# A change to a kernel

A Trainium2 kernel in raw Bass. Each change is traced through the code before it is run; then its result is given, and at the end why.

## The inputs

From the reference program:

~~~python
D_MODEL = 1024
BATCH = 1
SEQ = 256
DEPTH = 2
GRID_W = 64
CTX_LEN = 256
N_MIXERS = 4
ALPHA = (2 * DEPTH) ** 0.25
BETA = (8 * DEPTH) ** -0.25
LN_EPS = 1e-5
SHORT_CONV = 3
MOD_CHUNKS = 6
HY_ORDER = 2
HY_BANDS = 8
HY_EMB = 1 + 2 * HY_BANDS
HY_FILTER_W = 64
HY_TARGET = 1e-2
HY_FAST = 0.3
HY_SLOW = 1.5
RW_HEAD = 64
RW_HEADS = D_MODEL // RW_HEAD
RW_DECAY_LORA = 64
RW_AAA_LORA = 64
RW_GATE_LORA = 160
RW_GN_EPS = 64e-5
SSD_INNER = 2 * D_MODEL
SSD_HEAD = 64
SSD_HEADS = SSD_INNER // SSD_HEAD
SSD_STATE = 128
SSD_GROUPS = 4
SSD_CHUNK = 64
GDN_HEAD = 128
GDN_QK_HEADS = D_MODEL // GDN_HEAD
GDN_V_HEADS = 2 * GDN_QK_HEADS
GDN_CHUNK = 64
FFN_DENSE = 2816
N_EXPERTS = 8
TOP_K = 2
FFN_EXPERT = 3584
F32 = jnp.float32
kernel_name = 'hybrid_hyena_rwkv7_ssd_gdn_moe_trunk'
~~~

The reference program's inputs, by name, type and shape:

~~~text
x: float32 [1, 256, 1024]
c: float32 [1, 1024]
ctx: float32 [1, 256, 1024]
c_ctx: float32 [1024]
mod_w: float32 [2, 1024, 6144]
mod_b: float32 [2, 6144]
ln_g: float32 [2, 2, 1024]
ln_b: float32 [2, 2, 1024]
hy_w_in: float32 [1024, 3072]
hy_b_in: float32 [3072]
hy_conv_w: float32 [3, 3072]
hy_conv_b: float32 [3072]
hy_f_w1: float32 [17, 64]
hy_f_b1: float32 [64]
hy_f_w2: float32 [64, 64]
hy_f_b2: float32 [64]
hy_f_freq: float32 [2, 64]
hy_f_w3: float32 [64, 4096]
hy_decay: float32 [4, 1024]
hy_skip: float32 [2, 1024]
hy_w_out: float32 [1024, 1024]
hy_b_out: float32 [1024]
rw_mu: float32 [6, 1024]
rw_w_rkv: float32 [3, 1024, 1024]
rw_w0: float32 [2, 1024]
rw_w1: float32 [2, 1024, 64]
rw_w2: float32 [2, 64, 1024]
rw_a0: float32 [2, 1024]
rw_a1: float32 [2, 1024, 64]
rw_a2: float32 [2, 64, 1024]
rw_g1: float32 [1024, 160]
rw_g2: float32 [160, 1024]
rw_k_k: float32 [1024]
rw_k_a: float32 [1024]
rw_r_k: float32 [16, 64]
rw_lnx_g: float32 [1024]
rw_lnx_b: float32 [1024]
rw_w_out: float32 [1024, 1024]
ssd_w_in: float32 [1024, 5184]
ssd_conv_w: float32 [3, 3072]
ssd_conv_b: float32 [3072]
ssd_dt_bias: float32 [2, 32]
ssd_A_log: float32 [2, 32]
ssd_d_skip: float32 [32]
ssd_norm_g: float32 [2048]
ssd_w_out: float32 [2048, 1024]
gdn_w_in: float32 [1024, 6208]
gdn_conv_w: float32 [3, 4096]
gdn_dt_bias: float32 [2, 16]
gdn_A_log: float32 [2, 16]
gdn_norm_g: float32 [128]
gdn_w_out: float32 [2048, 1024]
ffn_w13: float32 [1, 1024, 5632]
ffn_w2: float32 [1, 2816, 1024]
moe_router: float32 [1, 1024, 8]
moe_w13: float32 [1, 8, 1024, 7168]
moe_w2: float32 [1, 8, 3584, 1024]
~~~

## The kernel

This version passes the check below. Parts that the changes do not touch are left out, as marked.

~~~python
from contextlib import ExitStack
import math
import numpy as np
import concourse.bass as bass
from concourse import mybir
F32 = mybir.dt.float32
F32R = mybir.dt.float32r
I32 = mybir.dt.int32
U32 = mybir.dt.uint32
ALU = mybir.AluOpType
ACT = mybir.ActivationFunctionType
AXX = mybir.AxisListType.X
P = 128
D = 1024
KT = D // P
# ... lines 16 to 25 left out
FT = FFN // P
C = 64
HN = 64
RW_GN_EPS = 64e-5
DECAY = math.exp(-0.5)
# ... lines 31 to 44 stand in the diff
        [("mod_b0", 48), ("mod_b1", 48)],
        [("ln_g", 32), ("ln_b", 32), ("hy_b_in", 24), ("hy_conv_b", 24)],
        [("hy_conv_w", 72), ("hy_b_out", 8), ("rw_mu", 48)],
# ... lines 48 to 57 left out
def constants():
    f64 = np.float64
    i = np.arange(P)
    ident = np.eye(P)
# ... lines 62 to 103 left out
           st_ready=14, out_y=1, y_copied=1, gn_mean=1, gn_cent=1, gn_sq=1, gn_var=1, gn_std=1, logs=2,
           bonus_in=1, bonus_full=1, pair_done=1, kk_raw=1, rate_used=2)
DVE_LINKS = 34
# ... lines 107 to 129 stand in the diff
    def __init__(self, eng, sem):
        self.eng, self.sem, self.n, self.base, self.off = eng, sem, 0, 0, 0
    def __call__(self, ins):
        self.n += 1
        ins.then_inc(self.sem, 1)
        self.eng.wait_ge(self.sem, self.off + self.base + self.n)
    def enter(self, i, per):
        self.base, self.n, self.per, self.off = self.base + self.n, 0, per, i * per
    def leave(self, count):
        assert self.n == self.per, (self.n, self.per)
        self.base, self.n, self.off = self.base + count * self.per, 0, 0
class Ring:
    def __init__(self, eng, loaded):
        self.eng, self.loaded, self.n, self.it16, self.free = eng, loaded, 0, 0, {}
    def slot_to_load(self, done):
        slot, self.n = self.n % RN, self.n + 1
        if slot in self.free:
            self.eng.wait_ge(*self.free[slot])
        self.free[slot] = done
        return slot
    def loaded_slot(self):
        n, self.n = self.n, self.n + 1
        self.eng.wait_ge(self.loaded[n % RN], self.it16 + 16 * (n // RN + 1))
# ... lines 153 to 167 left out
    def read_loop(self, chunks, body, first=0):
# ... lines 169 to 183 left out
def build(nc, a, out, consts):
    ctx = ExitStack()
    with ctx, nc.allow_non_contiguous_dma(reason="a few short columns"):
        sems = {}
        def sem(name):
            name = IN_GROUP.get(name, (name,))[0]
            if name not in sems:
                sems[name] = ctx.enter_context(nc.semaphore(name))
            return sems[name]
        arena = ctx.enter_context(nc.sbuf_tensor("arena", [P, ARENA], F32))
        bank = [ctx.enter_context(nc.psum_tensor(f"bank{i}", [P, 512], F32)) for i in range(8)]
        at = [0]
        arena_at = nc.sbuf_base - 4 * ARENA
        def split(name, first, *shape, dtype=F32R):
            v = nc.alloc_sbuf_tensor_at(name, [P, int(np.prod(shape))], dtype, offset=arena_at + 4 * first)
            return v[:, :].rearrange("p (a b) -> p a b", b=shape[-1])
        def mark(n=None):
            if n is not None:
                at[0] = n
            return at[0]
        def sb(*shape):
            n = int(np.prod(shape))
            v = arena[:, at[0]:at[0] + n]
            at[0] += n
            assert at[0] <= ARENA, at[0]
            if len(shape) == 2:
                v = v.rearrange("p (a b) -> p a b", b=shape[1])
            if len(shape) == 3:
                v = v.rearrange("p (a b c) -> p a b c", b=shape[1], c=shape[2])
            return v
        common = sb(7 * P + N_EXP)
        expert_no = common[:, 5 * P:5 * P + N_EXP]
        before, slot_no = common[:, 5 * P + N_EXP:6 * P + N_EXP], common[:, 6 * P + N_EXP:]
        ident, meanm, heads1, heads64, ones = (common[:, P * j:P * (j + 1)] for j in range(5))
# ... lines 218 to 224 left out
        ut_at = mark((mark() + 7) // 8 * 8)
        UT = sb(KT, T)
        ring_at = mark()
# ... lines 228 to 268 left out
        WH = [split("ring_high0", table, 2 * KT, P), split("ring_high1", mark(), 2 * KT, P)]
        WL = [split(f"ring_low{s}", ring_at + RS * s, 2 * KT, P) for s in range(RN)]
# ... lines 271 to 319 left out
        rt_w, logit, mx, ixf, comb = sb(KT, N_EXP), sb(2, 8), sb(2, 8), sb(2, 8), sb(2, 8)
        ix = sb(16).bitcast(U32)
        hot, chosen, place = sb(2, 8), sb(2, 8), sb(2, 8)
        slots, shares = sb(2, 2 * N_EXP + 1), sb(2, 2 * N_EXP + 1)
# ... lines 324 to 326 left out
        stat = sb(2, 4)
        diag = [sb(P), sb(P)]
# ... lines 329 to 351 stand in the diff
            tile, first, n = ROWS[name]
            assert j < n
            return vec[:, tile * P + first + j:tile * P + first + j + 1]
# ... lines 355 to 359 left out
        def dcol(name, i):
            tile, first, n = ROWS[name]
# ... lines 362 to 378 left out
        def waiter(eng, i):
            def w(name, c):
                if name in IN_GROUP:
                    _, n, size = IN_GROUP[name]
                    eng.wait_ge(sem(name), i * 2 * size + (c - 1) * size + n + 1)
                else:
                    eng.wait_ge(sem(name), i * PER[name] + c)
            return w
        def settle(eng):
# ... lines 388 to 395 stand in the diff
        block = ctx.enter_context(nc.Block())
        w_loaded = [sem(f"w_loaded{i}") for i in range(RN)]
        up_loaded = [sem(f"up_loaded{i}") for i in range(RN)]
        @block.sync
        def _(sp):
            ld = Ring(sp, w_loaded)
            def load(name, dst, src, n=16):
                sp.dma_start(dst, src).then_inc(sem(name), 16)
            load("ld_common", common, consts[0])
            for name in ROWS:
                tile, first, n = ROWS[name]
                src = {"mod_b0": a["mod_b"][0:1], "mod_b1": a["mod_b"][1:2], "c_ctx": a["c_ctx"],
# ... lines 408 to 433 left out
            w13 = a["ffn_w13"][0].rearrange("(k p) (h n) -> p k h n", p=P, h=2)
            def load13(f, s):
                dst = ring[s].rearrange("p (h k n) -> p h k n", h=2, n=P)
# ... lines 437 to 439 left out
            w2 = a["ffn_w2"][0].rearrange("(c p) n -> p c n", p=P)
# ... lines 441 to 454 left out
            sp.wait_ge(sem("hidden_full"), FT)
            with sp.Fori(0, KT) as i:
                sp.wait_ge(sem("stage_free"), i + 1)
                cols = bass.ds(i * P, P)
                sp.dma_start(wst.rearrange("p j k n -> p (j k) n"), wr[:, :, cols]).then_inc(sem("ld_pair"), 16)
                sp.dma_start(w2s, w2d[:, cols]).then_inc(sem("ld_pair"), 16)
                sp.dma_start(a2s, a2d[:, cols]).then_inc(sem("ld_pair"), 16)
                sp.dma_start(g2a, a["rw_g2"][0:P, cols]).then_inc(sem("ld_pair"), 16)
                sp.dma_start(g2b[0:GATE_LORA - P, :], a["rw_g2"][P:GATE_LORA, cols]).then_inc(sem("ld_pair"), 16)
            sp.wait_ge(sem("stage_free"), KT + 1)
            wo = a["rw_w_out"].rearrange("(k p) n -> p k n", p=P)
            load("ld_out", arena[:, x_at:x_at + low_k * D].rearrange("p (k n) -> p k n", n=D), wo[:, 0:low_k, :])
            load("ld_out", arena[:, wo_at:wo_at + (KT - low_k) * D].rearrange("p (k n) -> p k n", n=D), wo[:, low_k:, :])
            sp.wait_ge(sem("pair_done"), KT + 1)
            load("ld_router", rt_w, a["moe_router"][0].rearrange("(k p) e -> p k e", p=P))
            w13 = a["moe_w13"][0].rearrange("e (k p) n -> p (e k) n", p=P)
            w2 = a["moe_w2"][0].rearrange("e (k p) n -> p (e k) n", p=P)
# ... lines 472 to 492 stand in the diff
            for tt in range(2):
                sp.wait_ge(sem("final"), tt + 1)
                sp.dma_start(out[0, tt * P:(tt + 1) * P, :], OUT[:, tt, :]).then_inc(sem("stored"), 16)
            sp.wait_ge(sem("stored"), 32)
        @block.tensor
        def _(pe):
# ... lines 499 to 533 left out
            for n in range(2):
# ... lines 535 to 559 left out
                for o in range(8):
                    c, f, half = o // 4, o // 2 % 2, o % 2
# ... lines 562 to 591 left out
            pe.wait_ge(sem("u_ready"), 2)
# ... lines 593 to 612 left out
            for n in range(2):
# ... lines 614 to 625 left out
                def forward(g):
                    half, s = g // 2, g % 2
# ... lines 628 to 635 left out
                def inverse(g):
                    half, s = g // 2, g % 2
# ... lines 638 to 661 left out
            pe.wait_ge(sem("u_ready"), 4)
            def hidden(f):
                s = rg.loaded_slot()
                b = 2 * (s % 2)
                pe.wait_ge(up_loaded[s], rg.it16 + 16 * ((rg.n - 1 - ffn_start) // RN + 1))
                pe.wait_ge(sem("hidden_taken"), f + 1)
                pe.wait_ge(sem("ffn_low"), f + 3)
                wh, wl = WH[s % 2], WL[s]
                for h in range(2):
                    for k in range(KT):
                        c, uh, ul = h * KT + k, UH[k // 4][:, k % 4, :], UL[k // 4][:, k % 4, :]
                        pe.matmul(bank[b + h][:, :], wh[:, c, :], uh, start=(k == 0), stop=False)
                        pe.matmul(bank[b + h][:, :], wh[:, c, :], ul, start=False, stop=False)
                        last = pe.matmul(bank[b + h][:, :], wl[:, c, :], uh, start=False, stop=(k == KT - 1))
                last.then_inc(sem("hidden_full"), 1)
            rg.read_loop(FT, hidden)
            pe.wait_ge(sem("hidden_taken"), FT + 2)
            for c in range(FT // 2):
                s = rg.loaded_slot()
                pe.wait_ge(sem("ffn_low"), 2 + FT + 2 * c + 2)
                wh, wl = WH[s % 2], WL[s]
                for g in range(2):
                    for m in range(KT):
                        first, final = c + g == 0, c == FT // 2 - 1 and g == 1
# ... lines 686 to 721 left out
            def pair(i, more):
# ... lines 723 to 751 left out
                for d in range(2):
# ... lines 753 to 760 left out
                    for kind in range(3):
                        for h in range(2):
# ... lines 763 to 767 left out
                            for b in range(NB):
# ... lines 769 to 774 left out
                                else:
                                    src = (Bt, Kt)[b // 2][d]
# ... lines 777 to 893 left out
            project_keys(0, range(KT))
            with pe.Fori(0, KT - 1) as i:
# ... lines 896 to 903 stand in the diff
                if m >= 4:
                    pe.wait_ge(sem("residual_done"), 16 + m - 3)
# ... lines 906 to 915 left out
            pe.wait_ge(sem("u_ready"), 6)
# ... lines 917 to 928 left out
            for tt in range(2):
                for k in range(KT):
# ... lines 931 to 934 left out
                    last = pe.transpose(bank[b][:, (k % 4) * P:(k % 4) * P + P],
                                        UT[:, k, SEQ + tt * P:SEQ + tt * P + P], ident)
# ... lines 937 to 939 left out
            pe.matmul(places[:, 0:8], before, chosen[:, 0, :], start=True, stop=True)
            pe.matmul(places[:, 8:16], ones, chosen[:, 0, :], start=True, stop=False)
# ... lines 942 to 1019 stand in the diff
                act.dma_start(dst, src).then_inc(sem(name), 16)
            load("ld_sine", hw1[0:HY_EMB, :], a["hy_f_w1"])
            load("ld_sine", arena[:, feats_at:table0_end], consts[1][:, feats_at - table:])
            load("ld_sine", hw2[0:HY_W, :], a["hy_f_w2"])
            for j, s in enumerate([a["hy_f_b1"], a["hy_f_b2"], a["hy_f_freq"][0], a["hy_f_freq"][1]]):
# ... lines 1025 to 1040 left out
            act.activation(silu_c[:, :, 1], vec[:, 3 * P + 80:3 * P + 88], ACT.Silu).then_inc(sem("silu_ready"), 1)
# ... lines 1042 to 1044 left out
            for n in range(2):
                for q in range(4):
                    g = 4 * n + q
                    half, tt = q // 2, q % 2
# ... lines 1049 to 1056 left out
                for o in range(8):
                    act.wait_ge(sem("spectrum_full"), 8 * n + o + 1)
                    c, f, half = o // 4, o // 2 % 2, o % 2
# ... lines 1060 to 1110 left out
                act.wait_ge(sem("u_ready"), 3 + g)
                act.copy(UH[g], UT[:, 4 * g:4 * g + 4, :]).then_inc(sem("u_high"), 1)
            def silu(f, j):
# ... lines 1114 to 1132 left out
            with act.Fori(0, KT) as i:
# ... lines 1134 to 1166 left out
                for d in range(2):
# ... lines 1168 to 1195 left out
                    for h in range(2):
                        w("wu_full", 2 * d + h + 1)
                        act.copy(WU[d][h], b4(2 + h)).then_inc(sem("wu_ready"), 1)
                w("out_y", 1)
                act.copy(YF, bank[7][:, 0:SEQ]).then_inc(sem("y_copied"), 1)
# ... lines 1201 to 1205 left out
                act.activation(YS, YS, ACT.Exp, scale=-0.5).then_inc(sem("gn_std"), 1)
            layer_norm(3, 1, 0, SEQ)
            for n in range(6):
                act.wait_ge(sem("row_full"), 4 * n + 4)
                row = (rowG, rowg, rowb)[n // 2]
                act.copy(row[:, (n % 2) * 512:(n % 2) * 512 + 512], bank[ROW_BANKS[n]][:, :]).then_inc(sem("row_taken"), 1)
            act.wait_ge(sem("tok_full"), 1)
            for tt in range(2):
                for h in range(2):
                    act.copy(XTOK[:, tt, h * 512:h * 512 + 512], bank[1 + 2 * tt + h][:, :]).then_inc(sem("tok_taken"), 1)
            act.wait_ge(sem("gap"), 1)
            act.activation(w12[:, :, 1:2], w12[:, :, 0:1], ACT.Exp).then_inc(sem("gap_exp"), 1)
            for tt in range(2):
                for h in range(2):
# ... lines 1220 to 1263 stand in the diff
                    .then_inc(sem("fin_square"), 1)
                act.wait_ge(sem("fin_square"), tt + 1)
                act.activation(stat[:, tt, 2:3], stat[:, tt, 1:2], ACT.Sqrt, bias=eps[:, 0:1], scale=1.0 / D)\
                    .then_inc(sem("fin_std"), 1)
        @block.gpsimd
        def _(pool):
            for n in range(2):
                for q in range(4):
                    g = 4 * n + q
                    half, tt = q // 2, q % 2
# ... lines 1274 to 1277 left out
                    pool.tensor_tensor(kcs[:, 0, tt, cs], pr[0], pr[1], ALU.add).then_inc(sem("pool_taps"), 1)
                    pool.tensor_tensor(kcs[:, 1, tt, cs], pr[0], pr[1], ALU.subtract).then_inc(sem("taps_ready"), 1)
            for g in range(8):
                for f in range(2):
# ... lines 1282 to 1284 left out
                    pool.tensor_tensor(Y[:, g % 2, f, :], pr[0], pr[1], ALU.subtract).then_inc(sem("pool_re"), 1)
# ... lines 1286 to 1310 left out
        def _(dve):
# ... lines 1312 to 1338 left out
            for n in range(2):
                for q in range(4):
                    g = 4 * n + q
                    half, tt = q // 2, q % 2
# ... lines 1343 to 1358 left out
            def modulation(layer):
                dve.wait_ge(sem("mod_turned"), layer + 1)
                name = f"mod_b{layer}"
                tile, first, n = ROWS[name]
# ... lines 1363 to 1379 left out
                        last.then_inc(sem("u_ready"), 1)
# ... lines 1381 to 1393 left out
                dve.wait_ge(sem("ln_done"), 8 * n)
# ... lines 1395 to 1413 left out
            for m in range(24):
                dve.wait_ge(sem("proj_taken"), m + 1)
                dst = (cv[m % 2] if m < 8 else X1[:, m - 8, :] if m < 16 else X2[:, m - 16, :])
                dst = dst.rearrange("p (s t) -> p s t", s=2)
# ... lines 1418 to 1428 left out
            def products(n, g):
                half, s = g // 2, g % 2
# ... lines 1431 to 1447 left out
            def gating(n, g):
                half, s = g // 2, g % 2
# ... lines 1450 to 1532 left out
            tile, first, n = ROWS["rw_k_a"]
# ... lines 1534 to 1675 left out
            dve.tensor_tensor(w12[:, :, 0:1], mx[:, :, 1:2], mx[:, :, 0:1], ALU.subtract).then_inc(sem("gap"), 1)
# ... lines 1677 to 1687 left out
            dve.sem_inc(sem("routed"), 1)
# ... lines 1689 to 1691 left out
            link(dve.scalar_tensor_tensor(out=place, in0=bank[0][:, 16:32].rearrange("p (t e) -> p t e", t=2), scalar=1.0,
                                          in1=chosen, op0=ALU.add, op1=ALU.mult))
            for q in range(2):
                dve.tensor_copy(shares[:, :, q * N_EXP:(q + 1) * N_EXP], comb)
                last = dve.tensor_scalar(slots[:, :, q * N_EXP:(q + 1) * N_EXP], place, 1.0 + q * P, None, ALU.subtract)
            link(last)
            link(dve.tensor_reduce(most, bank[0][:, 32:40], AXX, ALU.max))
            dve.tensor_scalar(passes, most, float(P), 1.0, ALU.is_gt, ALU.add).then_inc(sem("routed"), 1)
# ... lines 1700 to 1763 stand in the diff
                link(dve.scalar_tensor_tensor(out=o, in0=XTOK[:, tt, :], scalar=float(ALPHA), in1=o, op0=ALU.mult,
                                              op1=ALU.add))
                link(dve.tensor_reduce(stat[:, tt, 0:1], o, AXX, ALU.add))
                link(dve.tensor_scalar(stat[:, tt, 0:1], stat[:, tt, 0:1], 1.0 / D, None, ALU.mult))
                dve.tensor_scalar(o, o, stat[:, tt, 0:1], None, ALU.subtract).then_inc(sem("fin_centred"), 1)
            for tt in range(2):
                o = OUT[:, tt, :]
# ... lines 1771 to 1773 left out
                dve.tensor_tensor(o, o, rowb, ALU.add).then_inc(sem("final"), 1)
# ... lines 1775 to 1796 left out
~~~

## The check

Each version is built for the chip and then run in the instruction-level simulator with its race detector on. The run must end, and the outputs must be finite and agree with the reference within bounds. A version can fail by a data race, a semaphore race, a deadlock, NaN or inf, wrong values, a read of memory that it has not written, or a refusal by the build. The simulator fills memory that was never written with NaN and refuses most reads of bytes that still belong to an earlier tile.

## Change 1, to the kernel above

~~~diff
--- before.py
+++ after.py
@@ -31,14 +31,18 @@
 GATE_LORA = 160
 N_EXP = 8
 FE = 3584
-EJ = FE // 512
+EC = 4
+EW = FE // EC
+EH = EW // 2
+EF = EW // P
 QN = 32
 LEVELS = (2, 4, 8, 16)
 ARENA = 53000
 RS = 2048
 RN = 6
 PIECES = 4
-ERN = 7
+ERN = 6
+PIECE = 2048
 ROWS = {}
 def _rows():
     for tile, names in enumerate([
@@ -107,23 +111,31 @@
 GROUPS = dict(gates=("sg", "rate"), exps=("e_incl", "e_inv", "e_excl"), decayed_all=("r_t", "k_t", "b_t", "a_t"),
               chunk_full=("m_full", "n_full", "g_full", "y_local"), chunk_taken=("mo_ready", "nd_ready", "gt_ready"))
 IN_GROUP = {name: (group, n, len(names)) for group, names in GROUPS.items() for n, name in enumerate(names)}
+def _expert_loads():
+    loads = []
+    for c in range(EC):
+        loads += [("gate", c, 0), ("gate", c, 1), ("up", c, 0), ("up", c, 1)]
+        if c:
+            loads += [("down", c - 1, 0), ("down", c - 1, 1)]
+    return loads + [("down", EC - 1, 0), ("down", EC - 1, 1)]
+LOADS = _expert_loads()
+assert len(LOADS) % ERN == 0
 def _expert_steps():
+    def pieces(name, ns=range(PIECES)):
+        return [f"{name}_{i}" for i in ns]
     pe, act, dve = [], [], []
-    def pieces(name):
-        return [f"{name}_{i}" for i in range(PIECES)]
-    act += pieces("high_gate0")
-    dve += pieces("low_gate0")
-    last = EJ - 1
-    for j in range(EJ):
-        pe += pieces(f"gate{j}") + [f"turned{j - 1}"] * (j > 0) + ["shares_turned"] * (j == 4) + pieces(f"up{j}")
-        pe += [f"y{j - 1}"] * (j > 0)
-        act += pieces(f"high_up{j}") + [f"silu{j}"] + [f"hidden{j - 1}"] * (j > 0) + ["shareT"] * (j == 4)
-        act += pieces(f"high_gate{j + 1}") * (j < last)
-        dve += pieces(f"low_up{j}") + ["share"] * (j == 3) + [f"h{j}"] + ["pick"] * (j == 4)
-        dve += pieces(f"low_gate{j + 1}") * (j < last)
-    pe += [f"turned{last}", f"y{last}", "gathered"] + [f"spread{o}" for o in range(4)]
-    act += [f"hidden{last}", "xg_high"]
-    dve += ["yg0", "yg1", "xg_low"] + [f"added{o}" for o in range(4)]
+    last = EC - 1
+    for c in range(EC):
+        pe += pieces(f"gate{c}") + ([f"turned{c - 1}"] if c else [f"spread{o}" for o in range(4)]) + pieces(f"up{c}")
+        pe += pieces(f"down{c - 1}") * (c > 0)
+        act += pieces(f"high_gate{c}") + ["yg_high"] * (c == 0) + pieces(f"high_up{c}") + [f"silu{c}"]
+        act += ([f"hidden_high{c - 1}"] + pieces(f"high_down{c - 1}")) * (c > 0)
+        dve += pieces(f"low_gate{c}") + ["yg_low"] * (c == 0) + ["h0"] * (c == 1) + pieces(f"low_up{c}")
+        dve += [f"added{o}" for o in range(4)] * (c == 0) + [f"hidden_low{c - 1}"] * (c > 0) + ["pick"] * (c == last)
+        dve += (pieces(f"low_down{c - 1}") + [f"h{c}"]) * (c > 0)
+    pe += [f"turned{last}", "gathered"] + pieces(f"down{last}")
+    act += pieces(f"high_down{last}", range(3)) + [f"hidden_high{last}"] + pieces(f"high_down{last}", [3]) + ["xg_high"]
+    dve += pieces(f"low_down{last}", range(3)) + [f"hidden_low{last}"] + pieces(f"low_down{last}", [3]) + ["xg_low"]
     return dict(expert_products=pe, expert_copies=act, expert_vectors=dve)
 STEPS = _expert_steps()
 class Chain:
@@ -329,23 +341,29 @@
         assert mark() <= table + 3400
         mark(xt_at)
         UTOK = sb(2, D)
-        HTOK = [sb(512), sb(512)]
-        sil2 = [sb(512), sb(512)]
+        HTOK, sil2 = sb(EW), sb(EW)
         assert mark() <= table
         mark(ring_at)
-        ering = [split(f"expert_w{s}", mark() + KT * 512 * s, KT, 512, dtype=F32) for s in range(ERN)]
-        mark(mark() + ERN * KT * 512)
+        ering = [split(f"expert_w{s}", mark() + KT * EH * s, 1, KT * EH, dtype=F32)[:, 0, :] for s in range(ERN)]
+        low = [split(f"w_low{s}", mark() + KT * EH * s, 1, KT * EH)[:, 0, :] for s in range(ERN)]
+        mark(mark() + ERN * KT * EH)
         OUT = sb(2, D)
-        high = [split(f"w_high{i}", ut_at + 1024 * i, 2, 512) for i in range(PIECES)]
-        low = [split(f"w_low{s}", ring_at + KT * 512 * s, KT, 512) for s in range(ERN)]
         mark((mark() + 7) // 8 * 8)
         XGH = split("xg_high", mark(), KT, P)
         XGL = split("xg_low", mark() + KT * P, KT, P)
         mark(mark() + 2 * KT * P)
-        HT = [sb(4, P), sb(4, P)]
-        YG = sb(D)
-        pick, share = sb(2, P), sb(2, P)
-        shareT = sb(2, P)
+        HTH = split("hid_high", mark(), EF, P)
+        HTL = split("hid_low", mark() + EW, EF, P)
+        mark(mark() + 2 * EW)
+        YGH = split("yg_high", mark(), 2, 512)
+        YGL = split("yg_low", mark() + D, 2, 512)
+        pickT = split("pick_turned", mark() + 2 * D, 2, P)
+        mark(mark() + 2 * D + 2 * P)
+        high = [split(f"w_high{i}", ut_at + PIECE * i if i < 2 else mark() + PIECE * (i - 2), 1, PIECE)[:, 0, :]
+                for i in range(PIECES)]
+        mark(mark() + 2 * PIECE)
+        pick = sb(2, P)
+        slot_share = sb(8)
         rowG, rowg, rowb = sb(D), sb(D), sb(D)
         assert mark() <= ARENA
         def col(name, j):
@@ -388,8 +406,15 @@
             eng.sem_inc(sem("settled"), 1)
         def ln_banks(n):
             return (7, 6) if n == 2 else (0, 1)
-        def slot_of(q):
-            return q % ERN
+        def piece(kind, tile, half, i):
+            if kind == "down":
+                v = tile.rearrange("p (k n) -> p k n", n=512)
+                return v[:, 0:4, :] if i == 0 else v[:, 4:EF, :]
+            return tile.rearrange("p (k n) -> p k n", n=EW)[:, 2 * i:2 * i + 2, :]
+        def high_piece(kind, n):
+            if kind == "down":
+                return high[n % PIECES].rearrange("p (k n) -> p k n", n=512)[:, 0:4 - n % 2, :]
+            return high[n % PIECES][:, 0:2 * EW].rearrange("p (k n) -> p k n", n=EW)
         def step(eng, steps, name, item):
             eng.wait_ge(sem(steps), (item + 1) * len(STEPS[steps]) + STEPS[steps].index(name) + 1)
         CHUNKS = [[0, 1, 2, 3, 4, 5, 6, 7], [3, 2, 1, 0, 7, 6, 5, 4]]
@@ -472,21 +497,18 @@
             n_passes = sp.alloc_register("n_passes")
             with sp.Fori(0, n_passes) as p:
                 with sp.Fori(0, N_EXP) as e:
-                    for q in range(3 * EJ):
-                        (j, r), (jb, rb) = divmod(q, 3), divmod((q - ERN) % (3 * EJ), 3)
-                        last = f"y{jb}" if rb == 2 else f"{('gate', 'up')[rb]}{jb}_{PIECES - 1}"
-                        step(sp, "expert_products", last,
+                    for q, (kind, c, half) in enumerate(LOADS):
+                        kind0, c0, half0 = LOADS[(q - ERN) % len(LOADS)]
+                        step(sp, "expert_products", f"{kind0}{c0}_{2 * half0 + 1}",
                              p * N_EXP + e - (1 if q < ERN else 0))
-                        if q == 5:
-                            sp.wait_ge(sem("ln_done"), 24)
-                            sp.wait_ge(sem("u_ready"), 6)
-                        s = slot_of(q)
-                        if r < 2:
-                            src = w13[:, bass.ds(e * KT, KT), r * FE + j * 512:r * FE + j * 512 + 512]
-                            dst = ering[s]
+                        s = q % ERN
+                        if kind == "down":
+                            src = w2[:, bass.ds(e * (FE // P) + EF * c, EF), half * 512:half * 512 + 512]
+                            dst = ering[s].rearrange("p (k n) -> p k n", n=512)
                         else:
-                            src = w2[:, bass.ds(e * (FE // P) + 4 * j, 4), :]
-                            dst = ering[s].rearrange("p a b -> p (a b)").rearrange("p (a b) -> p a b", b=D)
+                            first = (FE if kind == "up" else 0) + c * EW
+                            src = w13[:, bass.ds(e * KT + 4 * half, 4), first:first + EW]
+                            dst = ering[s].rearrange("p (k n) -> p k n", n=EW)
                         sp.dma_start(dst, src).then_inc(sem(f"ew_loaded{s}"), 16)
                 sp.wait_ge(sem("routed"), 2)
                 sp.reg_load(n_passes, passes[0:1, 0:1])
@@ -896,8 +918,7 @@
                 pair(i, True)
             pair(KT - 1, False)
             pe.wait_ge(sem("pair_done"), KT + 1)
-            first = STEPS["expert_products"].index("gathered")
-            pe.sem_inc(sem("expert_products"), first)
+            pe.sem_inc(sem("expert_products"), len(STEPS["expert_products"]))
             for m in range(KT):
                 if m == 0:
                     pe.wait_ge(sem("ld_out"), 32)
@@ -942,78 +963,90 @@
             pe.matmul(places[:, 8:16], before, chosen[:, 1, :], start=False, stop=True)
             pe.matmul(places[:, 16:24], ones, chosen[:, 0, :], start=True, stop=False)
             pe.matmul(places[:, 16:24], ones, chosen[:, 1, :], start=False, stop=True).then_inc(sem("places_full"), 1)
-            def gather(item):
-                step(pe, "expert_vectors", "pick", item - 1)
+            def gather(b0):
                 for k in range(KT):
                     for tt in range(2):
-                        last = pe.matmul(bank[6 + k // 4][:, (k % 4) * P:(k % 4) * P + P],
+                        last = pe.matmul(bank[b0 + k // 4][:, (k % 4) * P:(k % 4) * P + P],
                                          UTOK[:, tt, k * P:(k + 1) * P], pick[:, tt, :], start=(tt == 0), stop=(tt == 1))
+                return last
+            def hidden_products(kind, c, item):
+                b0 = 0 if kind == "gate" else 2
+                for n in range(PIECES):
+                    step(pe, "expert_vectors", f"low_{kind}{c}_{n}", item)
+                    s = LOADS.index((kind, c, n // 2)) % ERN
+                    wh, wl = high_piece(kind, n), piece(kind, low[s], n // 2, n % 2)
+                    for kk in range(2):
+                        k = 2 * n + kk
+                        for x, w_ in ((XGH, wh), (XGH, wl), (XGL, wh)):
+                            for v in range(2):
+                                last = pe.matmul(bank[b0 + v][:, 0:EH], x[:, k, :], w_[:, kk, v * EH:v * EH + EH],
+                                                 start=(k == 0 and x is XGH and w_ is wh),
+                                                 stop=(k == KT - 1 and x is XGL))
+                    last.then_inc(sem("expert_products"), 1)
+            def turn_hidden(c, item):
+                step(pe, "expert_vectors", f"h{c}", item)
+                for f in range(EF):
+                    last = pe.transpose(bank[6 + f // 4][:, (f % 4) * P:(f % 4) * P + P], HTOK[:, f * P:f * P + P], ident)
+                spare = bank[7][:, 3 * P:4 * P]
+                if c < 2:
+                    last = pe.transpose(spare, pick[:, c, :], ident)
+                if c == 2:
+                    for tt in range(2):
+                        last = pe.matmul(spare[:, 0:2 * N_EXP + 1], pick[:, tt, :], shares[:, tt, :],
+                                         start=(tt == 0), stop=(tt == 1))
                 last.then_inc(sem("expert_products"), 1)
-            def loaded(q, item):
-                s = slot_of(q)
-                pe.wait_ge(sem(f"ew_loaded{s}"), 48 * item + 16 * (q // ERN + 1))
-                return ering[s]
-            def hidden_products(j, r, item):
-                s_, b, name = slot_of(3 * j + r), 2 * (j % 2) + r, ("gate", "up")[r]
-                if j == 0 and r == 0:
-                    step(pe, "expert_vectors", "xg_low", item - 1)
-                if j < 2:
-                    step(pe, "expert_vectors", f"added{b}", item - 1)
-                else:
-                    step(pe, "expert_vectors", f"h{j - 2}", item)
-                for i_ in range(PIECES):
-                    step(pe, "expert_vectors", f"low_{name}{j}_{i_}", item)
-                    for k in (2 * i_, 2 * i_ + 1):
-                        wh, wl = high[i_][:, k % 2, :], low[s_][:, k, :]
-                        pe.matmul(bank[b][:, :], XGH[:, k, :], wh, start=(k == 0), stop=False)
-                        pe.matmul(bank[b][:, :], XGH[:, k, :], wl, start=False, stop=False)
-                        last = pe.matmul(bank[b][:, :], XGL[:, k, :], wh, start=False, stop=(k == KT - 1))
+            def down_products(c, item):
+                step(pe, "expert_vectors", f"hidden_low{c}", item)
+                for n in range(PIECES):
+                    step(pe, "expert_vectors", f"low_down{c}_{n}", item)
+                    half, i_ = n // 2, n % 2
+                    s = LOADS.index(("down", c, half)) % ERN
+                    wh, wl = high_piece("down", n), piece("down", low[s], half, i_)
+                    for f in range(4 * i_, EF if i_ else 4):
+                        for x, w_ in ((HTH, wh), (HTH, wl), (HTL, wh)):
+                            last = pe.matmul(bank[4 + half][:, :], x[:, f, :], w_[:, f - 4 * i_, :],
+                                             start=(c == 0 and f == 0 and x is HTH and w_ is wh),
+                                             stop=(c == EC - 1 and f == EF - 1 and x is HTL))
                     last.then_inc(sem("expert_products"), 1)
-            def turn_hidden(j, item):
-                step(pe, "expert_vectors", f"h{j}", item)
-                if j:
-                    step(pe, "expert_copies", f"hidden{j - 1}", item)
-                for f in range(4):
-                    last = pe.transpose(bank[6][:, f * P:f * P + P], HTOK[j % 2][:, f * P:f * P + P], ident)
-                last.then_inc(sem("expert_products"), 1)
-            def down_products(j, item):
-                w_ = loaded(3 * j + 2, item).rearrange("p a b -> p (a b)").rearrange("p (a b) -> p a b", b=D)
-                step(pe, "expert_copies", f"hidden{j}", item)
-                for f in range(4):
-                    for half in range(2):
-                        last = pe.matmul(bank[4 + half][:, :], HT[j % 2][:, f, :], w_[:, f, half * 512:half * 512 + 512],
-                                         start=(j == 0 and f == 0), stop=(j == EJ - 1 and f == 3))
-                last.then_inc(sem("expert_products"), 1)
+            def spread(item):
+                step(pe, "expert_vectors", "yg_low", item)
+                for o in range(4):
+                    tt, half = divmod(o, 2)
+                    pe.matmul(bank[4 + o][:, :], pickT[:, tt, :], YGH[:, half, :], start=True, stop=False)
+                    pe.matmul(bank[4 + o][:, :], pickT[:, tt, :], YGL[:, half, :], start=False, stop=True)\
+                        .then_inc(sem("expert_products"), 1)
             pe.wait_ge(sem("tok_taken"), 8)
-            gather(0)
-            step(pe, "expert_copies", "xg_high", -1)
-            pe.sem_inc(sem("expert_products"), len(STEPS["expert_products"]) - first - 1)
+            pe.wait_ge(sem("first_expert"), 1)
+            gather(0).then_inc(sem("first_expert"), 1)
             pe.wait_ge(sem("routed"), 2)
             n_passes = pe.value_load(passes[0:1, 0:1], min_val=1, max_val=2)
+            pe.wait_ge(sem("first_expert"), 4)
             with pe.Fori(0, n_passes) as p:
                 with pe.Fori(0, N_EXP) as e:
                     item = p * N_EXP + e
-                    for j in range(EJ):
-                        hidden_products(j, 0, item)
-                        if j:
-                            turn_hidden(j - 1, item)
-                        if j == 4:
-                            step(pe, "expert_vectors", "share", item)
-                            for tt in range(2):
-                                last = pe.transpose(bank[7][:, tt * P:tt * P + P], share[:, tt, :], ident)
-                            last.then_inc(sem("expert_products"), 1)
-                        hidden_products(j, 1, item)
-                        if j:
-                            down_products(j - 1, item)
-                    turn_hidden(EJ - 1, item)
-                    down_products(EJ - 1, item)
-                    gather(item + 1)
-                    for o in range(4):
-                        tt, half = divmod(o, 2)
-                        if o < 2:
-                            step(pe, "expert_vectors", f"yg{half}", item)
-                        pe.matmul(bank[o][:, :], shareT[:, tt, :], YG[:, half * 512:half * 512 + 512],
-                                  start=True, stop=True).then_inc(sem("expert_products"), 1)
+                    for c in range(EC):
+                        if c == 0:
+                            step(pe, "expert_vectors", "xg_low", item - 1)
+                        else:
+                            step(pe, "expert_copies", f"silu{c - 1}", item)
+                        hidden_products("gate", c, item)
+                        if c == 0:
+                            spread(item)
+                            step(pe, "expert_vectors", f"h{EC - 1}", item - 1)
+                        else:
+                            if c == 1:
+                                step(pe, "expert_vectors", "added3", item)
+                            turn_hidden(c - 1, item)
+                        hidden_products("up", c, item)
+                        if c == EC - 1:
+                            step(pe, "expert_copies", f"silu{c}", item)
+                        if c:
+                            down_products(c - 1, item)
+                    turn_hidden(EC - 1, item)
+                    step(pe, "expert_vectors", "pick", item)
+                    gather(0).then_inc(sem("expert_products"), 1)
+                    down_products(EC - 1, item)
+            spread(n_passes * N_EXP)
         @block.scalar
         def _(act):
             def load(name, dst, src):
@@ -1220,44 +1253,59 @@
                     act.wait_ge(sem("tok_full"), 2 if 2 * tt + h < 3 else 3)
                     act.copy(UTOK[:, tt, h * 512:h * 512 + 512], bank[(5, 6, 7, 1)[2 * tt + h]][:, :])\
                         .then_inc(sem("tok_taken"), 1)
-            def copy_gathered(item):
-                step(act, "expert_products", "gathered", item - 1)
+            def copy_gathered():
                 for g in range(2):
-                    last = act.copy(XGH[:, 4 * g:4 * g + 4, :].rearrange("p a b -> p (a b)"), bank[6 + g][:, :])
+                    last = act.copy(XGH[:, 4 * g:4 * g + 4, :].rearrange("p a b -> p (a b)"), bank[g][:, :])
+                return last
+            def hidden_high(c, item):
+                step(act, "expert_products", f"turned{c}", item)
+                if c < 2:
+                    act.copy(pickT[:, c, :], bank[7][:, 3 * P:4 * P])
+                for g, n in enumerate((4, EF - 4)):
+                    last = act.copy(HTH[:, 4 * g:4 * g + n, :].rearrange("p a b -> p (a b)"), bank[6 + g][:, 0:n * P])
                 last.then_inc(sem("expert_copies"), 1)
-            def copy_hidden(j, item):
-                step(act, "expert_products", f"turned{j}", item)
-                act.copy(HT[j % 2].rearrange("p a b -> p (a b)"), bank[6][:, :]).then_inc(sem("expert_copies"), 1)
-            def high_digits(j, r, item):
-                s_, name = slot_of(3 * j + r), ("gate", "up")[r]
-                act.wait_ge(sem(f"ew_loaded{s_}"), 48 * item + 16 * ((3 * j + r) // ERN + 1))
-                for i_ in range(PIECES):
-                    former = f"gate{j}_{i_}" if r else f"up{(j - 1) % EJ}_{i_}"
-                    step(act, "expert_products", former, item - (1 if j == 0 and r == 0 else 0))
-                    act.copy(high[i_], ering[s_][:, 2 * i_:2 * i_ + 2, :]).then_inc(sem("expert_copies"), 1)
-            act.sem_inc(sem("expert_copies"), len(STEPS["expert_copies"]) - 1)
-            copy_gathered(0)
+            def high_digits(kind, c, item, ns=range(PIECES)):
+                for n in ns:
+                    q = LOADS.index((kind, c, n // 2))
+                    if n % 2 == 0:
+                        act.wait_ge(sem(f"ew_loaded{q % ERN}"), 16 * len(LOADS) // ERN * item + 16 * (q // ERN + 1))
+                    kind0, c0, half0 = LOADS[q - PIECES // 2]
+                    step(act, "expert_products", f"{kind0}{c0}_{2 * half0 + n % 2}", item - (1 if q < PIECES // 2 else 0))
+                    act.copy(high_piece(kind, n), piece(kind, ering[q % ERN], n // 2, n % 2))\
+                        .then_inc(sem("expert_copies"), 1)
+            def yield_high(item):
+                step(act, "expert_products", f"down{EC - 1}_{PIECES - 1}", item - 1)
+                for half in range(2):
+                    last = act.activation(YGH[:, half, :], bank[4 + half][:, :], ACT.Copy, scale=slot_share[:, 0:1])
+                last.then_inc(sem("expert_copies"), 1)
+            act.sem_inc(sem("expert_copies"), len(STEPS["expert_copies"]))
+            act.wait_ge(sem("first_expert"), 2)
+            copy_gathered().then_inc(sem("first_expert"), 1)
             act.wait_ge(sem("routed"), 2)
             n_passes = act.value_load(passes[0:1, 0:1], min_val=1, max_val=2)
+            act.wait_ge(sem("first_expert"), 4)
             with act.Fori(0, n_passes) as p:
                 with act.Fori(0, N_EXP) as e:
                     item = p * N_EXP + e
-                    high_digits(0, 0, item)
-                    for j in range(EJ):
-                        high_digits(j, 1, item)
-                        step(act, "expert_products", f"gate{j}_{PIECES - 1}", item)
-                        step(act, "expert_vectors", f"h{(j - 2) % EJ}", item - (1 if j < 2 else 0))
-                        act.activation(sil2[j % 2], bank[2 * (j % 2)][:, :], ACT.Silu).then_inc(sem("expert_copies"), 1)
-                        if j:
-                            copy_hidden(j - 1, item)
-                        if j == 4:
-                            step(act, "expert_products", "shares_turned", item)
-                            act.copy(shareT.rearrange("p a b -> p (a b)"), bank[7][:, 0:2 * P])\
-                                .then_inc(sem("expert_copies"), 1)
-                        if j < EJ - 1:
-                            high_digits(j + 1, 0, item)
-                    copy_hidden(EJ - 1, item)
-                    copy_gathered(item + 1)
+                    for c in range(EC):
+                        high_digits("gate", c, item)
+                        if c == 0:
+                            yield_high(item)
+                        high_digits("up", c, item)
+                        step(act, "expert_products", f"gate{c}_{PIECES - 1}", item)
+                        step(act, "expert_vectors", f"h{(c - 1) % EC}", item - (1 if c == 0 else 0))
+                        for v in range(2):
+                            last = act.activation(sil2[:, v * EH:v * EH + EH], bank[v][:, 0:EH], ACT.Silu)
+                        last.then_inc(sem("expert_copies"), 1)
+                        if c:
+                            hidden_high(c - 1, item)
+                            high_digits("down", c - 1, item)
+                    high_digits("down", EC - 1, item, range(3))
+                    hidden_high(EC - 1, item)
+                    high_digits("down", EC - 1, item, [3])
+                    step(act, "expert_products", "gathered", item)
+                    copy_gathered().then_inc(sem("expert_copies"), 1)
+            yield_high(n_passes * N_EXP)
             for tt in range(2):
                 act.wait_ge(sem("fin_centred"), tt + 1)
                 act.activation(XTOK[:, tt, :], OUT[:, tt, :], ACT.Square, accum_out=stat[:, tt, 1:2])\
@@ -1700,64 +1748,84 @@
             def choose(item):
                 for tt in range(2):
                     last = dve.tensor_scalar(pick[:, tt, :], slot_no, slots[:, tt, bass.ds(item, 1)], None, ALU.is_equal)
-                last.then_inc(sem("expert_vectors"), 1)
-            first = STEPS["expert_vectors"].index("pick")
-            dve.sem_inc(sem("expert_vectors"), first)
-            choose(0)
-            def gathered_low(item):
-                step(dve, "expert_copies", "xg_high", item - 1)
+                return last
+            def gathered_low():
                 for g in range(2):
-                    last = dve.tensor_tensor(XGL[:, 4 * g:4 * g + 4, :].rearrange("p a b -> p (a b)"), bank[6 + g][:, :],
+                    last = dve.tensor_tensor(XGL[:, 4 * g:4 * g + 4, :].rearrange("p a b -> p (a b)"), bank[g][:, :],
                                              XGH[:, 4 * g:4 * g + 4, :].bitcast(F32).rearrange("p a b -> p (a b)"),
                                              ALU.subtract)
+                return last
+            def low_digits(kind, c, item, ns=range(PIECES)):
+                for n in ns:
+                    s = LOADS.index((kind, c, n // 2)) % ERN
+                    step(dve, "expert_copies", f"high_{kind}{c}_{n}", item)
+                    dve.tensor_tensor(piece(kind, low[s], n // 2, n % 2), piece(kind, ering[s], n // 2, n % 2),
+                                      high_piece(kind, n).bitcast(F32), ALU.subtract)\
+                        .then_inc(sem("expert_vectors"), 1)
+            def yield_low(item):
+                step(dve, "expert_copies", "yg_high", item)
+                for half in range(2):
+                    last = dve.scalar_tensor_tensor(out=YGL[:, half, :], in0=bank[4 + half][:, :], scalar=slot_share[:, 0:1],
+                                                    in1=YGH[:, half, :].bitcast(F32), op0=ALU.mult, op1=ALU.subtract)
                 last.then_inc(sem("expert_vectors"), 1)
-            def low_digits(j, r, item):
-                s_, name = slot_of(3 * j + r), ("gate", "up")[r]
-                for i_ in range(PIECES):
-                    step(dve, "expert_copies", f"high_{name}{j}_{i_}", item)
-                    w_ = ering[s_][:, 2 * i_:2 * i_ + 2, :]
-                    dve.tensor_tensor(low[s_][:, 2 * i_:2 * i_ + 2, :], w_, high[i_].bitcast(F32), ALU.subtract)\
-                        .then_inc(sem("expert_vectors"), 1)
+            def add_spread(item):
+                for o in range(4):
+                    tt, half = divmod(o, 2)
+                    step(dve, "expert_products", f"spread{o}", item)
+                    sums = OUT[:, tt, half * 512:half * 512 + 512]
+                    dve.tensor_tensor(sums, sums, bank[4 + o][:, :], ALU.add).then_inc(sem("expert_vectors"), 1)
+            def hidden(c, item):
+                step(dve, "expert_products", f"up{c}_{PIECES - 1}", item)
+                step(dve, "expert_copies", f"silu{c}", item)
+                for v in range(2):
+                    last = dve.tensor_tensor(HTOK[:, v * EH:v * EH + EH], sil2[:, v * EH:v * EH + EH],
+                                             bank[2 + v][:, 0:EH], ALU.mult)
+                last.then_inc(sem("expert_vectors"), 1)
+            def hidden_low(c, item):
+                step(dve, "expert_copies", f"hidden_high{c}", item)
+                for g, n in enumerate((4, EF - 4)):
+                    last = dve.tensor_tensor(HTL[:, 4 * g:4 * g + n, :].rearrange("p a b -> p (a b)"),
+                                             bank[6 + g][:, 0:n * P],
+                                             HTH[:, 4 * g:4 * g + n, :].bitcast(F32).rearrange("p a b -> p (a b)"),
+                                             ALU.subtract)
+                last.then_inc(sem("expert_vectors"), 1)
+            choose(0).then_inc(sem("first_expert"), 1)
             link(dve.memset(OUT, 0.0))
-            lows = STEPS["expert_vectors"].index("xg_low")
-            step(dve, "expert_vectors", "pick", -1)
-            dve.sem_inc(sem("expert_vectors"), lows - first - 1)
-            gathered_low(0)
-            step(dve, "expert_vectors", "xg_low", -1)
-            dve.sem_inc(sem("expert_vectors"), len(STEPS["expert_vectors"]) - lows - 1)
+            link(dve.memset(slot_share, 0.0))
+            link(dve.memset(pickT.bitcast(F32), 0.0))
+            dve.sem_inc(sem("expert_vectors"), len(STEPS["expert_vectors"]))
+            dve.wait_ge(sem("first_expert"), 3)
+            gathered_low().then_inc(sem("first_expert"), 1)
             dve.wait_ge(sem("routed"), 2)
             n_passes = dve.value_load(passes[0:1, 0:1], min_val=1, max_val=2)
             with dve.Fori(0, n_passes) as p:
                 with dve.Fori(0, N_EXP) as e:
                     item = p * N_EXP + e
-                    low_digits(0, 0, item)
-                    for j in range(EJ):
-                        low_digits(j, 1, item)
-                        if j == 3:
-                            for tt in range(2):
-                                last = dve.tensor_scalar(share[:, tt, :], slot_no, slots[:, tt, bass.ds(item, 1)],
-                                                         shares[:, tt, bass.ds(item, 1)], ALU.is_equal, ALU.mult)
-                            last.then_inc(sem("expert_vectors"), 1)
-                        step(dve, "expert_products", f"up{j}_{PIECES - 1}", item)
-                        step(dve, "expert_copies", f"silu{j}", item)
-                        dve.tensor_tensor(HTOK[j % 2], sil2[j % 2], bank[2 * (j % 2) + 1][:, :], ALU.mult)\
-                            .then_inc(sem("expert_vectors"), 1)
-                        if j == 4:
-                            choose(item + 1)
-                        if j < EJ - 1:
-                            low_digits(j + 1, 0, item)
-                    step(dve, "expert_products", f"y{EJ - 1}", item)
-                    for half in range(2):
-                        dve.tensor_copy(YG[:, half * 512:half * 512 + 512], bank[4 + half][:, :])\
-                            .then_inc(sem("expert_vectors"), 1)
-                    gathered_low(item + 1)
-                    step(dve, "expert_vectors", "added3", item - 1)
-                    for o in range(4):
-                        tt, half = divmod(o, 2)
-                        step(dve, "expert_products", f"spread{o}", item)
-                        sums = OUT[:, tt, half * 512:half * 512 + 512]
-                        dve.tensor_tensor(sums, sums, bank[o][:, :], ALU.add).then_inc(sem("expert_vectors"), 1)
-            step(dve, "expert_vectors", "added3", n_passes * N_EXP - 1)
+                    for c in range(EC):
+                        low_digits("gate", c, item)
+                        if c == 0:
+                            yield_low(item)
+                        if c == 1:
+                            hidden(0, item)
+                        low_digits("up", c, item)
+                        if c == 0:
+                            add_spread(item)
+                        else:
+                            hidden_low(c - 1, item)
+                            if c == EC - 1:
+                                step(dve, "expert_products", f"turned{c - 1}", item)
+                                dve.tensor_copy(slot_share[:, 0:1], bank[7][:, bass.ds(3 * P + item, 1)])
+                                choose(item + 1).then_inc(sem("expert_vectors"), 1)
+                            low_digits("down", c - 1, item)
+                            hidden(c, item)
+                    low_digits("down", EC - 1, item, range(3))
+                    hidden_low(EC - 1, item)
+                    low_digits("down", EC - 1, item, [3])
+                    step(dve, "expert_copies", "xg_high", item)
+                    gathered_low().then_inc(sem("expert_vectors"), 1)
+            yield_low(n_passes * N_EXP)
+            add_spread(n_passes * N_EXP)
+            step(dve, "expert_vectors", "added3", n_passes * N_EXP)
             for tt in range(2):
                 o = OUT[:, tt, :]
                 link(dve.tensor_tensor(o, o, rowG, ALU.mult))
~~~

### Trace

1. Hunks in order.
   - Constants: EC=4, EW=896, EH=448, EF=7, ERN=6, PIECE=2048.
   - `_expert_loads` is new and `_expert_steps` is rewritten.
   - Arena: 6 slots of 3584 words, HTH/HTL, YGH/YGL, `pickT`, four `high` buffers (two in UT, two new), `slot_share`.
   - Helpers `piece` and `high_piece` appear; `slot_of` goes.
   - SP: half-tile loads; the `ln_done` 24 / `u_ready` 6 waits go.
   - PE: `sem_inc` by the full list; gather to banks 0/1; gate in 0/1, up in 2/3, down in 4/5, turns in 6/7, spread in 4 to 7; new semaphore `first_expert`; a spread after the loop.
   - ACT and DVE: matching copies, digits and yields, one more yield after the loop.

2. Loads. LOADS is gate0 q0-1, up0 q2-3, gate1 q4-5, up1 q6-7, down0 q8-9, then six for each of c=2 and c=3, then down3 q22-23: 24 in all, four per slot per item. ACT waits `16 * len(LOADS) // ERN * item + 16 * (q // ERN + 1)`, which is 64·item plus 16 to 64. A gate half is 4·896=3584 words and a down half 7·512=3584, so both fill a slot. For q=6 SP waits `gate0_1`, the last reader of slot 0. The counts agree.

3. Do list order and program order agree? PE issues gate0 (4), spread (4), up0 (4); then 13 for each of c=1..3; then turned3, gathered, down3 (4): 57, as the list has it. ACT issues high_gate0 (indices 0-3), `yg_high` (index 4), high_up0, silu0 and so on, ending high_down3_3, `xg_high`. DVE issues low_gate0 (0-3), `yg_low` (4), low_up0, added0-3, low_gate1, h0 and so on. Inside a full item every list matches.

4. First trip. `first_expert` runs DVE choose 1, PE gather 2, ACT copy 3, DVE subtract 4; each increment follows a wait for the one before, so no wait can be met by another's increment. Does the first spread add rubbish? `slot_share` and `pickT` are zeroed, and bank 4 (XTOK) and bank 5 (UTOK) hold 512 written columns each, so YGH and YGL are 0 for finite contents.

5. Can a bank be overwritten early?
   - Banks 0/1: gate c waits `silu{c-1}`, and gather follows the `silu3` wait.
   - Banks 2/3: up c follows `h{c-1}`, inside `turn_hidden` or by the explicit `h3` wait of item-1.
   - Banks 4/5: spread waits `yg_low`, and down0 comes after the `added3` wait.
   - Banks 6/7: turn c follows down c-1, which waits `hidden_low{c-1}`. The `slot_share` read of bank 7 precedes low_down2 on DVE, which down2 needs before turned3.
   
   Each is ordered.

6. SBUF reuse. HTOK is rewritten by `hidden(c)` after `up{c}_3`, issued on PE after turned{c-1}. HTH is rewritten after turned{c}, which follows down c-1. `pick` is rewritten only after turned2. `high[n]` waits for the product two loads earlier, and q=0 uses `LOADS[-2]`, down3, of item-1. All close on printed waits.

7. Removed wait. Slot 5 now covers ring_at+17920 to 21504. Old slots 0 to 4 ended at 20480 and needed no `ln_done` wait, so 1024 words now load earlier than before. Which data sits there stands in the left-out arena lines. This stays open.

8. `shares[:, tt, :]` now feeds 17 columns to a matmul, while the printed writes cover columns 0 to 15. An initialisation may stand in left-out lines. Column 16 of the result is never taken, since `3 * P + item` ends at item 15. Open, minor.

9. Mid-item progress, c=1. PE gate1 needs silu0 and low_gate1. DVE does low_gate1, then h0 after up0_3; turned0 follows, then up1. ACT's silu1 needs h0 and gate1_3, and hidden_high0 needs turned0. No cycle. At the end turned3 needs h3, and high_down3_3 needs down2_3, already issued before turned3. No cycle there either.

10. Does the tail after the loops have enough increments? Let N = n_passes·8 and L the length of the ACT list. ACT starts with `act.sem_inc(sem("expert_copies"), len(STEPS["expert_copies"]))`, and N items add N·L, so the count is (N+1)·L. Then `yield_high(n_passes * N_EXP)` runs. Its wait, `down3_3` of item N-1, is the last PE step and is met; it adds one increment, giving (N+1)·L+1.

11. DVE then runs `yield_low(n_passes * N_EXP)`, whose first line is `step(dve, "expert_copies", "yg_high", item)`. By `(item + 1) * len(STEPS[steps]) + STEPS[steps].index(name) + 1` with index 4, it waits for (N+1)·L+5. Inside the loop the four high_gate0 pieces supply the other four; in the tail nothing does. ACT goes on to `act.wait_ge(sem("fin_centred"), tt + 1)`, which DVE increments only after its tail.

12. Does any other line raise `expert_copies`? The printed ACT tail has no `sem_inc` between `yield_high` and the final norm, and those activations increment `fin_square` and `fin_std`. The same gap recurs: PE's `spread(n_passes * N_EXP)` waits `yg_low` at offset 5, where DVE would supply one; `add_spread` waits `spread0` at offset 5, where PE's first spread would supply one. So DVE holds at offset 5 with the count at 1, PE waits for DVE, ACT for `fin_centred`, and SP for `final`.

13. Ranking. The tail stall holds for either value of n_passes and on every schedule. The early slot 5 load and column 16 of `shares` come sooner in the run but rest on unseen lines. The forecast is a deadlock after the last expert, at DVE's final `yield_low`.

Verdict before the run: it deadlocks (chance of passing: 3 in 100).

### Result

The version deadlocked.

~~~text
DeadlockException: Deadlock detected!
simulate(): machine quiescent with 30 timeline(s) still parked — deadlock:
  core 0 I-6416: parked on SemWait { wait: SyncWait { sync_type: semaphore, id: 222, ant_name: Some("expert_vectors"), wait_mode: sem_ge_reg, wait_value: None, wait_reg: Some("PE_tmp_6413") }, receive_overhead_ns: 29 }
  core 0 I-662: parked on SemWait { wait: SyncWait { sync_type: semaphore, id: 133, ant_name: Some("final"), wait_mode: sem_ge_imm, wait_value: Some(1), wait_reg: None }, receive_overhead_ns: 0 }
  core 0 I-7568: parked on SemWait { wait: SyncWait { sync_type: semaphore, id: 243, ant_name: Some("fin_centred"), wait_mode: sem_ge_imm, wait_value: Some(1), wait_reg: None }, receive_overhead_ns: 8 }
[cut]
~~~

## Trying a fix

Steps 10 to 12 found it: PE's `spread` parks on `expert_vectors` (I-6416), ACT on `fin_centred` (I-7568), SP on `final` (I-662); DVE's entry is cut. The repair supplies the omitted list entries after self-waits; the closing `added3` wait needs `low_up0`'s four too.

~~~diff
--- before.py
+++ after.py
@@ -1047,4 +1047,6 @@
                     gather(0).then_inc(sem("expert_products"), 1)
                     down_products(EC - 1, item)
+            step(pe, "expert_products", f"down{EC - 1}_{PIECES - 1}", n_passes * N_EXP - 1)
+            pe.sem_inc(sem("expert_products"), PIECES)
             spread(n_passes * N_EXP)
         @block.scalar
@@ -1306,4 +1308,6 @@
                     step(act, "expert_products", "gathered", item)
                     copy_gathered().then_inc(sem("expert_copies"), 1)
+            step(act, "expert_copies", "xg_high", n_passes * N_EXP - 1)
+            act.sem_inc(sem("expert_copies"), PIECES)
             yield_high(n_passes * N_EXP)
             for tt in range(2):
@@ -1824,5 +1828,9 @@
                     step(dve, "expert_copies", "xg_high", item)
                     gathered_low().then_inc(sem("expert_vectors"), 1)
+            step(dve, "expert_vectors", "xg_low", n_passes * N_EXP - 1)
+            dve.sem_inc(sem("expert_vectors"), PIECES)
             yield_low(n_passes * N_EXP)
+            step(dve, "expert_vectors", "yg_low", n_passes * N_EXP)
+            dve.sem_inc(sem("expert_vectors"), PIECES)
             add_spread(n_passes * N_EXP)
             step(dve, "expert_vectors", "added3", n_passes * N_EXP)
~~~

The tail counts now reach offset 5 for `yg_high` and `yg_low`, 5 to 8 for the spreads, and 4 + 1 + 4 + 4 = 13 for `added3`. Each bulk increment follows its engine's wait for the increments already counted, so none can release an earlier wait. No space changes. The main risks are wrong values or an error at the early slot 5 load, whose neighbours are not printed. Chance of passing: 84 in 100.

The patched version passed the check.

The run confirms that the supplied counts let all three tails end, with outputs in bounds; the patched version was not run on a chip. The patch cures the fault, since the omitted entries have no work in the tail. It gives up no part of the change; each engine only waits for its own earlier steps. No run tested the four bulk increments singly. Each uses `PIECES`, so a reordering of the lists that changes how many entries are skipped would break them; a count from `STEPS[...].index` would be another way.

## Why change 1 failed

The code decides this. `step` waits for `(item + 1) * len(STEPS[steps]) + STEPS[steps].index(name) + 1`, so a semaphore must have passed every earlier name in the list. Before the change no step of the lists ran after the loops: DVE only waited there for `added3` of the last item, and every item supplied its whole list.

A chip would hang too: the Trainium skill's page on debugging hangs lists unsatisfiable semaphore waits as a cause (not run).

The trace in hindsight. The forecast was right. Step 11 decided it, with the count from step 10, and step 12 carried the stall to the other engines.

The doubts of steps 7 and 8 rested on left-out lines. The patch changes neither the early slot 5 load nor column 16 of `shares`, so both remain in the patched version, and the check accepted them there; neither was run on a chip.

To carry over. When a change runs part of a loop body again after the loop, and waits are counted by position in a step list, add up each semaphore for the shortened tail and compare it with every position awaited there.
